# A change to a kernel

A Trainium2 kernel in Tile for eight cores. Each change is traced through the code before it is run; then its result is given, and at the end why.

## The inputs

From the reference program:

~~~python
D_MODEL = 1024
BATCH = 1
SEQ = 256
DEPTH = 2
HEAD_DIM = 64
FOX_HEADS = 8
SB_HEADS = 8
DIFF_HEADS = 4
DIFF_VDIM = 2 * HEAD_DIM
FOX_WIDTH = FOX_HEADS * HEAD_DIM
SB_WIDTH = SB_HEADS * HEAD_DIM
DIFF_QK_WIDTH = DIFF_HEADS * 2 * HEAD_DIM
DIFF_V_WIDTH = DIFF_HEADS * DIFF_VDIM
BRANCH_WIDTH = 512
N_BRANCHES = 3
Q_BLOCK = 128
FFN_DIM = 3584
N_EXPERTS = 8
TOP_K = 2
RMS_EPS = 1e-6
ALIBI_MAX_BIAS = 8.0
N_DENSE = (DEPTH + 1) // 2
N_MOE = DEPTH // 2
SPLIT_SIZES = (FOX_WIDTH, FOX_WIDTH, FOX_WIDTH, FOX_HEADS,
               SB_WIDTH, SB_WIDTH, SB_WIDTH,
               DIFF_QK_WIDTH, DIFF_QK_WIDTH, DIFF_V_WIDTH,
               N_BRANCHES * D_MODEL)
IN_DIM = sum(SPLIT_SIZES)
kernel_name = 'hybrid_fox_stickbreak_diffattn_moe_block'
_drawn_inputs = setup_float32
def setup_float32(seed: int = 0) -> dict:
    key = jax.random.key(0)
    ks = jax.random.split(key, 20)
    f32 = jnp.float32
    def nrm(k, shape, s):
        return jax.random.normal(k, shape, f32) * s
    return {
        'x': nrm(ks[0], (BATCH, SEQ, D_MODEL), 1.0),
        'c': nrm(ks[1], (BATCH, D_MODEL), 1.0),
        'w_ada': nrm(ks[2], (DEPTH, 2, D_MODEL, 3 * D_MODEL), D_MODEL ** -0.5),
        'b_ada': nrm(ks[3], (DEPTH, 2, 3 * D_MODEL), 0.01),
        'norm_g': 1.0 + nrm(ks[4], (DEPTH, 4, D_MODEL), 0.02),
        'w_in': nrm(ks[5], (DEPTH, D_MODEL, IN_DIM), D_MODEL ** -0.5),
        'fox_f_bias': 2.0 + nrm(ks[6], (DEPTH, FOX_HEADS), 0.5),
        'diff_lambda': nrm(ks[7], (DEPTH, 4, HEAD_DIM), 0.1),
        'diff_subln_g': 1.0 + nrm(ks[8], (DEPTH, DIFF_VDIM), 0.02),
        'w_branch': nrm(ks[9], (DEPTH, N_BRANCHES, BRANCH_WIDTH, D_MODEL), BRANCH_WIDTH ** -0.5),
        'w_out': nrm(ks[10], (DEPTH, D_MODEL, D_MODEL), D_MODEL ** -0.5),
        'ffn_w_gate': nrm(ks[11], (N_DENSE, D_MODEL, FFN_DIM), D_MODEL ** -0.5),
        'ffn_w_up': nrm(ks[12], (N_DENSE, D_MODEL, FFN_DIM), D_MODEL ** -0.5),
        'ffn_w_down': nrm(ks[13], (N_DENSE, FFN_DIM, D_MODEL), FFN_DIM ** -0.5),
        'moe_router': nrm(ks[14], (N_MOE, D_MODEL, N_EXPERTS), D_MODEL ** -0.5),
        'moe_w_gate': nrm(ks[15], (N_MOE, N_EXPERTS, D_MODEL, FFN_DIM), D_MODEL ** -0.5),
        'moe_w_up': nrm(ks[16], (N_MOE, N_EXPERTS, D_MODEL, FFN_DIM), D_MODEL ** -0.5),
        'moe_w_down': nrm(ks[17], (N_MOE, N_EXPERTS, FFN_DIM, D_MODEL), FFN_DIM ** -0.5),
    }
def setup_float32(seed=0):
    import zlib
    import numpy as np
    out = dict(_drawn_inputs(seed))
    spreads = {}
    factors = {}
    for name, (base, spread) in spreads.items():
        noise = np.random.default_rng([zlib.crc32(name.encode()), seed]).standard_normal(out[name].shape)
        drawn = base * np.exp(spread * noise) if base else spread * noise
        out[name] = __import__('jax').numpy.asarray(drawn.astype(out[name].dtype))
    for name, factor in factors.items():
        out[name] = (out[name] * factor).astype(out[name].dtype)
    return out
def setup_inputs():
    return {k: jnp.asarray(v).astype(jnp.bfloat16) for k, v in setup_float32(0).items()}
~~~

## The kernel

This version passes the check below. Parts that the changes do not touch are left out, as marked.

~~~python
import math
from concourse import mybir
import concourse.bass as bass
from concourse.masks import make_identity
BF = mybir.dt.bfloat16
HF = mybir.dt.float16
F32 = mybir.dt.float32
AF = mybir.ActivationFunctionType
OP = mybir.AluOpType
AX = mybir.AxisListType
C8 = ("core_a", "core_b", "hbm")
G = [list(range(8))]
D = 1024
S = 256
NEG = -60000.0
FT = [0, 128, 256, 320]
I32 = mybir.dt.int32
U32 = mybir.dt.uint32
ET = mybir.EngineType
def input_shard_spec():
    return {
        "w_out": (None, C8, None),
# ... lines 23 to 32 left out
def kernel(tc, ins, outs):
    nc = tc.nc
    out = outs[0]
    pid_sp = nc.sync.partition_id()
    pid_dve = nc.vector.partition_id()
    last = []
    LIMIT = 3.3
    def wload(o, i):
        n = 1
        for d in o.shape:
            n *= d
        cost = 2 * n * (2 if o.shape[-1] < 256 else 1) / 330e3
        ins_ = nc.sync.dma_start(out=o, in_=i)
        tot = cost
        for q in range(len(last) - 1, -1, -1):
            if tot + last[q][1] > LIMIT:
                tc.add_manual_dep(ins_.ins, last[q][0].ins.name,
                                  mybir.DependencyInfo(mybir.DependencyClass.Sync, mybir.DependencyReason.DATA), reason="pace")
                break
            tot += last[q][1]
        last.append((ins_, cost))
        return ins_
    def after(a, b):
        tc.add_manual_dep(a.ins, b.ins.name,
                          mybir.DependencyInfo(mybir.DependencyClass.NoSync, mybir.DependencyReason.DATA), reason="order")
    PE, ACT, DVE = nc.tensor, nc.scalar, nc.vector
    WA, WB = 0, 0
    act = ACT.activation
    def table(f):
        ACT.preload_act_table(f)
    def exp_table():
        ACT.preload_act_table_set("natural_log_exp_and_others")
    with tc.sbuf_pool(name="const", bufs=1) as cp, tc.sbuf_pool(name="wgt", bufs=1) as wp, \
# ... lines 66 to 68 left out
        crow = cp.tile([8, 128], BF, name="crow")
        nc.sync.dma_start(out=crow[:], in_=ins["c"].rearrange("o (k p) -> (o k) p", p=128))
        prow = cp.tile([128, 128], BF, name="prow")
        DVE.memset(prow[:], 0.0)
        ACT.dma_start(out=prow[8:72, :], in_=ins["norm_g"].rearrange("l n (k p) -> (l n k) p", p=128))
        ACT.dma_start(out=prow[72:84, :], in_=ins["b_ada"].rearrange("l h (t p) -> (l h t) p", p=128))
        ACT.dma_start(out=prow[84:86, :], in_=ins["diff_subln_g"][:, :])
        dlam = cp.tile([128, 2, 4, 64], BF, name="dlam")
        ACT.dma_start(out=dlam[:], in_=ins["diff_lambda"].rearrange("l a b -> (l a b)").unsqueeze(0).broadcast_to([128, 512]).rearrange("p (l a b) -> p l a b", l=2, a=4))
        rout = cp.tile([128, 8, 8], BF, name="rout")
        ACT.dma_start(out=rout[:], in_=ins["moe_router"][0].rearrange("(k p) e -> p k e", p=128))
        exp_table()
        x_sb = ap.tile([128, 2, D], BF, name="x_sb", tag="yr")
        for t in range(2):
            wload(x_sb[:, t], ins["x"][0].rearrange("(t p) d -> p t d", p=128)[:, t])
        def slot(nm):
            return wp.tile([128, 12288], BF, name=nm, tag="big", bufs=5)
        wada = {}
        adas = slot("adas")
        def load_ada(l, h):
            t = adas[:, 3072 * (2 * l + h):3072 * (2 * l + h) + 3072].rearrange("p (k f) -> p k f", k=8)
            src = ins["w_ada"][l, h].rearrange("(k p) f -> p k f", p=128)
            for q in range(4):
                wload(t[:, 2 * q:2 * q + 2], src[:, 2 * q:2 * q + 2])
            wada[l, h] = t
        load_ada(0, 0)
        xo = ap.tile([32, D], BF, name="xo", tag="at")
        nc.sync.dma_start(out=xo[:], in_=ins["x"][0, bass.ds(pid_sp * 32, 32), :])
        fb = cp.tile([128, 2], BF, name="fb")
        for l in range(2):
            nc.sync.dma_start(out=fb[:, l:l + 1], in_=ins["fox_f_bias"][l, bass.ds(pid_sp, 1)].unsqueeze(0).broadcast_to([128, 1]))
        identb = cp.tile([128, 128], BF, name="identb")
        make_identity(nc, identb[:])
        ident = cp.tile([128, 128], HF, name="ident")
        make_identity(nc, ident[:])
        def const(name, dt, v, n=128):
            t = cp.tile([128, n], dt, name=name)
            DVE.memset(t[:], v)
            return t
        def sel(t, step, op, fill, base, cm):
            nc.gpsimd.affine_select(out=t[:], in_=t[:], pattern=[[step, t.shape[-1]]], compare_op=op, fill=fill, base=base, channel_multiplier=cm)
        eps = const("eps", F32, 1e-6, 1)
        ones = const("ones", HF, 1.0)
        twos = const("twos", BF, 2.0)
# ... lines 113 to 118 left out
        big = ap.tile([128, 384], F32, name="big", tag="gm")
        DVE.memset(big[:], 0.0)
        sgs = [ap.tile([128, 256], BF, name=f"sgs{i}") for i in range(2)]
        ats = [ap.tile([128, 256], BF, name=f"ats{i}") for i in range(5)]
# ... lines 123 to 126 left out
        sl = ap.tile([128, 4, 256], F32, name="sl", tag="oe")
# ... lines 128 to 133 left out
        iota = cp.tile([128, 512], HF, name="iota")
        nc.gpsimd.iota(iota[:], pattern=[[1, 512]], base=1, channel_multiplier=0, allow_small_or_imprecise_dtypes=True)
        iota8 = cp.tile([128, 8], F32, name="iota8")
        nc.gpsimd.iota(iota8[:], pattern=[[1, 8]], base=0, channel_multiplier=0, allow_small_or_imprecise_dtypes=True)
        def warm(n, w=512):
            if n:
                t = pp.tile([128, 512], F32, name="warm", tag="bank0")
                for _ in range(n):
                    PE.matmul(t[:, 0:w], ident[:], iotaz[:, 0:w], start=True, stop=True)
        W = {}
        def load_mixer(l):
            wi = ins["w_in"][l].rearrange("(k p) f -> p k f", p=128)
            hdp = pid_sp // 2
            sl_ = slot(f"mix{l}")
            o = [0]
            def part(n, k):
                o[0] += n
                return sl_[:, o[0] - n:o[0]].rearrange("p (k f) -> p k f", k=k)
            t2 = part(3072, 8)
            t1 = part(3072, 8)
            t3 = part(3072, 8)
            tb = part(1024, 8)
            tb2 = part(512, 4)
            to = part(1024, 1)[:, 0, :]
            tf = part(8, 8)
            wload(tf, wi[:, :, bass.ds(pid_sp + 1536, 1)])
            def dpart(j, b):
                for q in range(2):
                    wload(t2[:, 4 * q:4 * q + 4, 128 * j:128 * j + 128], wi[:, 4 * q:4 * q + 4, bass.ds(hdp * 128 + b, 128)])
            def hpart(j, b):
                wload(t1[:, :, 64 * j:64 * j + 64], wi[:, :, bass.ds(pid_sp * 64 + b, 64)])
            dpart(0, 3080)
            dpart(1, 3592)
            for j, b in enumerate([0, 1544, 512, 2056]):
                hpart(j, b)
            dpart(2, 4104)
            hpart(4, 1024)
            hpart(5, 2568)
            for j in range(3):
                for q in range(2):
                    wload(t3[:, 4 * q:4 * q + 4, 128 * j:128 * j + 128], wi[:, 4 * q:4 * q + 4, bass.ds(pid_sp * 128 + 4616 + 1024 * j, 128)])
            wload(tb[0:64], ins["w_branch"][l, 0].rearrange("(r p) f -> p r f", p=64))
            wload(tb[64:128], ins["w_branch"][l, 1].rearrange("(r p) f -> p r f", p=64))
            wload(tb2, ins["w_branch"][l, 2].rearrange("(r p) f -> p r f", p=128))
            wload(to, ins["w_out"][l])
            W[l] = (t1, t2, tf, t3, tb, tb2, to)
        def load_ffn(gsrc, usrc, dsrc, nm, clear=False):
            sl_ = slot(f"ffn{nm}")
            t = sl_[:, 0:7168].rearrange("p (k j f) -> p k j f", k=8, j=2)
            g = gsrc.rearrange("(k p) f -> p k f", p=128)
            u = usrc.rearrange("(k p) f -> p k f", p=128)
            for q in range(4):
                wload(t[:, 2 * q:2 * q + 2, 0, :], g[:, 2 * q:2 * q + 2, :])
                wload(t[:, 2 * q:2 * q + 2, 1, :], u[:, 2 * q:2 * q + 2, :])
            d = sl_[:, 7168:7168 + 4096].rearrange("p (k f) -> p k f", k=4)
            if clear:
                DVE.memset(d[0:64, 3, :], 0.0)
            ds_ = dsrc[0:384].rearrange("(k p) f -> p k f", p=128)
            for q in range(3):
                wload(d[:, q:q + 1, :], ds_[:, q:q + 1, :])
            wload(d[64:128, 3, :], dsrc[384:448, :])
            return t, d
        load_mixer(0)
        for (l, h) in [(0, 1), (1, 0), (1, 1)]:
            load_ada(l, h)
        pc_ = pp.tile([128, 1024], BF, name="ppar", tag="bank5")
        PE.transpose(pc_[:, 0:8], crow[:], identb[0:8, 0:8])
        c_sb = cp.tile([128, 8], F32, name="c_sb")
        DVE.tensor_copy(c_sb[:], pc_[:, 0:8])
        cs = cp.tile([128, 8], F32, name="cs")
# ... lines 204 to 207 left out
        csil = cp.tile([128, 8, 2], BF, name="csil")
        DVE.tensor_copy(csil[:, :, 0], cs[:])
        DVE.tensor_tensor(csil[:, :, 1], cs[:], csil[:, :, 0], op=OP.subtract)
        ppar2 = pp.tile([128, 1024], BF, name="ppar2", tag="bank6")
        PE.transpose(ppar2[:, 0:128], prow[:], identb[:])
        par = cp.tile([128, 128], F32, name="par")
# ... lines 214 to 217 left out
        identf = cp.tile([8, 8], F32, name="identf")
        DVE.tensor_copy(identf[:], ident[0:8, 0:8])
        iotaz = cp.tile([128, 512], BF, name="iotaz")
        DVE.memset(iotaz[:], 0.0)
        def ada_mm(ps, i, l, h):
            w = wada[l, h]
            for t in range(3):
                for k in range(8):
                    PE.matmul(ps[:, 6 * i + 2 * t:6 * i + 2 * t + 2], w[:, k, 128 * t:128 * t + 128], csil[:, k, :], start=(k == 0), stop=(k == 7))
        def gather(dst, src, pattern, **kw):
            with tc.collective(replica_groups=G, shared_outs=[dst], sems=1) as cc:
                (r,) = cc.sems
                n = cc.remote_dma_broadcast_einops(dst, src, remote_sem=r, **{kw.get("kind", "repeat"): pattern})
                cc.wait_inc(r, n, acquire=[dst])
        mods = {}
        ss = cp.tile([128, 2], F32, name="ss")
        rs0 = cp.tile([128, 2], F32, name="rs0")
        junk = ap.tile([128, D], F32, name="junk", tag="P")
        xh = ap.tile([128, 2, D], HF, name="xh", tag="yb")
# ... lines 237 to 241 left out
        psa = pp.tile([128, 512], F32, name="ada00", tag="bank7")
        ada_mm(psa, 0, 0, 0)
        ar = cp.tile([128, 3], F32, name="adar00")
        DVE.tensor_reduce(ar[:], psa[:, 0:6].rearrange("p (t a) -> p t a", a=2), axis=AX.X, op=OP.add)
        m0 = cp.tile([128, 3], F32, name="m0")
        DVE.tensor_tensor(m0[:], ar[:], bada[:, 0, :], op=OP.add)
        M0 = cp.tile([128, 24], F32, name="M0")
        gather(M0[:].rearrange("p (r t) -> p r t", t=3), m0[:], "R p t -> S p R t")
        mods[0, 0] = M0[:]
        pxt = [pp.tile([128, 4, 256], HF, name=f"xt{k}", tag=f"bank{k}") for k in range(2)]
# ... lines 252 to 254 left out
        half = DVE.snap(pid_dve % 2)
# ... lines 256 to 258 left out
        mb = cp.tile([128, 256], HF, name="mb")
        DVE.tensor_tensor(mb[:], big[:, bass.ds(128 - half * 128, 256)], sl[:].rearrange("p a b -> p (a b)")[:, bass.ds(hd * 256, 256)], op=OP.add)
        def prep(l, h):
            m = mods[l, h]
            A = cp.tile([128, 8], F32, name=f"A{l}{h}")
            DVE.tensor_scalar_add(A[:], m[:, 8:16], 1.0)
            DVE.tensor_tensor(A[:], A[:], gall[:, l, 2 * h, :], op=OP.mult)
            GG = cp.tile([128, 8], F32, name=f"GG{l}{h}")
            DVE.tensor_tensor(GG[:], m[:, 16:24], gall[:, l, 2 * h + 1, :], op=OP.mult)
            return A, m[:, 0:8], GG
        mp = {(0, 0): prep(0, 0)}
        nlam = cp.tile([128, 2], F32, name="nlam")
        for l in range(2):
            lam_init = 0.8 - 0.6 * math.exp(-0.3 * l)
            pr = sp.tile([128, 2, 64], F32, name="pr")
            dv = dlam[:, l].rearrange("p (a b) f -> p a b f", b=2)
            DVE.tensor_tensor(pr[:], dv[:, :, 0, :], dv[:, :, 1, :], op=OP.mult)
            s2 = sp.tile([128, 2], F32, name="s2")
            DVE.tensor_reduce(s2[:], pr[:], axis=AX.X, op=OP.add)
            act(s2[:], s2[:], AF.Exp)
            DVE.tensor_tensor(nlam[:, l:l + 1], s2[:, 1:2], s2[:, 0:1], op=OP.subtract)
            DVE.tensor_scalar_add(nlam[:, l:l + 1], nlam[:, l:l + 1], -lam_init)
        hT = ap.tile([128, 8, S], HF, name="hT0", tag="hev", bufs=2)
        A, B, _ = mp[0, 0]
# ... lines 283 to 288 left out
        nfb = cp.tile([128, 2], F32, name="nfb")
        DVE.tensor_scalar_mul(nfb[:], fb[:], -1.0)
        xT = cp.tile([128, 8, 32], F32, name="xT")
        sxx = cp.tile([128, 32], F32, name="sxx")
        msm = cp.tile([128, 3, 3], F32, name="msm")
        M3 = cp.tile([128, 3, 24], F32, name="M3")
        rout32 = cp.tile([128, 8, 8], F32, name="rout32")
        def small_setup():
            pt = pp.tile([128, 1024], BF, name="xot", tag="bank6")
            for k in range(8):
                PE.transpose(pt[:, 32 * k:32 * k + 32], xo[:, 128 * k:128 * k + 128], identb[0:32, 0:32])
            DVE.tensor_copy(xT[:].rearrange("p k t -> p (k t)"), pt[:, 0:256])
            own_squares()
            DVE.tensor_copy(rout32[:], rout[:])
        def own_squares():
            sq = sp.tile([128, 8, 32], BF, name="sqx")
            act(sq[:], xT[:], AF.Square)
            st = pp.tile([128, 512], F32, name="stx", tag="bank7")
            for k in range(8):
                PE.matmul(st[:, 0:32], ones[:], sq[:, k, :], start=(k == 0), stop=(k == 7))
            DVE.tensor_copy(sxx[:], st[:, 0:32])
        def later_mods():
            ps = pp.tile([128, 512], F32, name="adas", tag="bank7")
            for i, (l, h) in enumerate([(0, 1), (1, 0), (1, 1)]):
                ada_mm(ps, i, l, h)
            r = cp.tile([128, 9], F32, name="adarr")
            DVE.tensor_reduce(r[:], ps[:, 0:18].rearrange("p (t a) -> p t a", a=2), axis=AX.X, op=OP.add)
            DVE.tensor_tensor(msm[:].rearrange("p a t -> p (a t)"), r[:], bada[:, 1:4, :].rearrange("p a t -> p (a t)"), op=OP.add)
            MM = cp.tile([128, 8, 9], F32, name="MM")
            gather(MM[:], msm[:].rearrange("p a t -> p (a t)"), "R p t -> S p R t")
            return MM
        def later_prep(MM):
            DVE.tensor_copy(M3[:].rearrange("p a (r t) -> p a r t", t=3), MM[:].rearrange("p r (a t) -> p a r t", t=3))
            for i, (l, h) in enumerate([(0, 1), (1, 0), (1, 1)]):
                mods[l, h] = M3[:, i, :]
                mp[l, h] = prep(l, h)
        def bk(v):
            return v.unsqueeze(2).broadcast_to([128, 8, 32])
        def bt(v):
            return v.unsqueeze(1).broadcast_to([128, 8, 32])
        def rsqrt_ms(o, i):
            act(o, i, AF.Ln, scale=1.0 / D, bias=eps[:])
            act(o, o, AF.Exp, scale=-0.5)
        def chain(yps, l, h, nxt, MM=None, warms=(0, 0)):
            y3 = yps.rearrange("p (k t) -> p k t", t=32)
            sqy = sp.tile([128, 8, 32], BF, name="sqy")
            act(sqy[:], y3, AF.Square)
            yg = sp.tile([128, 8, 32], F32, name="yg")
            DVE.tensor_tensor(yg[:], y3, bk(mp[l, h][2][:]), op=OP.mult)
            st = pp.tile([128, 512], F32, name="st", tag="bank7")
            for k in range(8):
                PE.matmul(st[:, 0:32], ones[:], sqy[:, k, :], start=(k == 0), stop=(k == 7))
            r = sp.tile([128, 32], F32, name="rstd")
            if nxt is not None:
                xy = sp.tile([128, 8, 32], BF, name="xy")
                DVE.tensor_tensor(xy[:], xT[:], yg[:], op=OP.mult)
                sgg = sp.tile([128, 8, 32], BF, name="sgg")
                act(sgg[:], yg[:], AF.Square)
                for k in range(8):
                    PE.matmul(st[:, 32:64], ones[:], sgg[:, k, :], start=(k == 0), stop=(k == 7))
                for k in range(8):
                    PE.matmul(st[:, 64:96], twos[:], xy[:, k, :], start=(k == 0), stop=(k == 7))
            rsqrt_ms(r[:], st[:, 0:32])
            if nxt is None:
                DVE.tensor_tensor(yg[:], yg[:], bt(r[:]), op=OP.mult)
                DVE.tensor_tensor(xT[:], xT[:], yg[:], op=OP.add)
                return
            early = MM is None
            xa = sp.tile([128, 8, 32], F32, name="xa")
            ya_ = sp.tile([128, 8, 32], F32, name="yga")
            if early:
                A, B, _ = mp[nxt]
                DVE.tensor_tensor(xa[:], xT[:], bk(A[:]), op=OP.mult)
                DVE.tensor_tensor(ya_[:], yg[:], bk(A[:]), op=OP.mult)
            q = sp.tile([128, 32], F32, name="qs")
            DVE.tensor_tensor(q[:], st[:, 32:64], r[:], op=OP.mult)
            DVE.tensor_tensor(q[:], q[:], st[:, 64:96], op=OP.add)
            DVE.tensor_tensor(q[:], q[:], r[:], op=OP.mult)
            DVE.tensor_tensor(q[:], q[:], sxx[:], op=OP.add)
            r2 = sp.tile([128, 32], F32, name="rstd2")
            rsqrt_ms(r2[:], q[:])
# ... lines 370 to 372 left out
            else:
# ... lines 374 to 376 left out
                A, B, _ = mp[nxt]
                DVE.tensor_tensor(xa[:], xT[:], bk(A[:]), op=OP.mult)
            DVE.tensor_tensor(xa[:], xa[:], bt(r2[:]), op=OP.mult)
            hm = sp.tile([128, 8, 32], HF, name="hm")
            DVE.tensor_tensor(hm[:], xa[:], bk(B), op=OP.add)
            ev = ap.tile([128, 8, S], HF, name="hev", tag="hev", bufs=2)
            gather(ev[:].rearrange("p k (r t) -> p k r t", t=32), hm[:], "R p k t -> S p k R t")
            lga = None
            if nxt == (1, 1):
                hm32 = sp.tile([128, 8, 32], F32, name="hm32", tag="yga")
                DVE.tensor_tensor(hm32[:], xa[:], bk(B), op=OP.add)
                pl = pp.tile([128, 512], F32, name="pl", tag="bank3")
                for k in range(8):
                    PE.matmul(pl[0:8, 0:32], rout32[:, k, :], hm32[:, k, :], start=(k == 0), stop=(k == 7))
                lgo = sp.tile([8, 32], F32, name="lgo")
                DVE.tensor_copy(lgo[:], pl[0:8, 0:32])
                lga = sp.tile([8, 8, 32], F32, name="lga")
                gather(lga[:], lgo[:], "R p t -> S p R t")
            if early:
                DVE.tensor_tensor(yg[:], yg[:], bt(r[:]), op=OP.mult)
                DVE.tensor_tensor(xT[:], xT[:], yg[:], op=OP.add)
            if nxt != (1, 1):
                own_squares()
            warm(warms[1])
            return ev, lga
        def reduce_y(yacc, between=None, warms=0):
            yb = ap.tile([128, 8, 8, 32], HF, name="yb")
            for i in range(4):
                eng = DVE.tensor_copy if i % 2 == 0 else ACT.copy
                eng(yb[:].rearrange("p s k t -> p k s t")[:, 2 * i:2 * i + 2], yacc[i][:].rearrange("p (k s t) -> p k s t", k=2, t=32))
            yr = ap.tile([128, 8, 256], HF, name="yr")
            gather(yr[:], yb[:].rearrange("p s k t -> p s (k t)"), "R p S f -> S p R f", kind="rearrange")
            res = between() if between is not None else None
            warm(warms)
            py = pp.tile([128, 512], F32, name="pyr", tag="bank6")
            for r in range(8):
                PE.matmul(py[:, 0:256], ident[:], yr[:, r, :], start=(r == 0), stop=(r == 7))
            return py[:, 0:256], res
        def accs():
            return [pp.tile([128, 512], F32, name=f"yacc{i}", tag=f"bank{2 + i}") for i in range(4)]
        pid_pe = PE.partition_id()
        half_pe = PE.snap(pid_pe % 2)
        def mixer(l, hT, fill=None):
            t1, t2, tf, t3, tb, tb2, to = W[l]
            lam_init = 0.8 - 0.6 * math.exp(-0.3 * l)
            def bank(b, name, dt=F32):
                return pp.tile([128, 512 if dt == F32 else 1024], dt, name=name, tag=f"bank{b}")
            def acc(o, lhs, rhs):
                for k in range(8):
                    PE.matmul(o, lhs(k), rhs(k), start=(k == 0), stop=(k == 7))
            def mm(o, a, b, start=False, stop=False):
                PE.matmul(o, a, b, start=start, stop=stop, skip_group_check=True)
            def hk(k):
                return hT[:, k, :]
            pf = bank(7, "pf")
            for t in range(2):
                acc(pf[:, t:t + 1], lambda k: hT[:, k, 128 * t:128 * t + 128], lambda k: tf[:, k, :])
            pd = bank(2, "pd")
            acc(pd[:, 0:128], lambda k: t2[:, k, 0:128], lambda k: hT[:, k, bass.ds(half_pe * 128, 128)])
            f1 = sp.tile([128, 2], F32, name="f1")
            DVE.tensor_scalar(f1[:], pf[:, 0:2], -1.0, nfb[:, l:l + 1], op0=OP.mult, op1=OP.add)
            f2 = sp.tile([128, 2], F32, name="f2")
            act(f2[:], f1[:], AF.Abs)
            act(f2[:], f2[:], AF.Exp, scale=-1.0)
            act(f2[:], f2[:], AF.Ln, bias=1.0)
            sf = sp.tile([128, 2], F32, name="sf")
            DVE.scalar_tensor_tensor(sf[:], f1[:], 0.0, f2[:], op0=OP.max, op1=OP.add)
            sfh = sp.tile([128, 2, 2], HF, name="sfh")
            DVE.tensor_copy(sfh[:, 0, :], sf[:])
            DVE.tensor_tensor(sfh[:, 1, :], sf[:], sfh[:, 0, :], op=OP.subtract)
            nsf = sp.tile([128, 4, 128], HF, name="nsf")
            DVE.tensor_copy(nsf[:], sfh[:].rearrange("p a t -> p (a t)").unsqueeze(2).broadcast_to([128, 4, 128]))
            dq = sp.tile([128, 128], HF, name="dq")
            DVE.tensor_scalar_mul(dq[:], pd[:, 0:128], 0.125)
            acc(pd[:, 256:512], lambda k: t2[:, k, 128:256], hk)
            dk = sp.tile([128, 256], HF, name="dk")
            ACT.copy(dk[:], pd[:, 256:512])
            pq = bank(0, "pq")
            acc(pq[:, 0:256], lambda k: t1[:, k, 0:128], hk)
            qT = sp.tile([128, 256], HF, name="qT")
# ... lines 457 to 462 left out
            mx = sp.tile([128, 4], F32, name="mx")
            sm = sp.tile([128, 4], F32, name="sm")
            rc = sp.tile([128, 4], F32, name="rc")
            pde = sp.tile([128, 2, 256], HF, name="pde")
# ... lines 467 to 469 left out
            kT = sp.tile([128, 256], HF, name="kT")
# ... lines 471 to 477 left out
            dgd = sp.tile([128, 2, 128], HF, name="dgd")
# ... lines 479 to 495 left out
            az = sp.tile([128, 384], F32, name="az")
# ... lines 497 to 508 left out
            vd = sp.tile([128, 2, 128], HF, name="vd")
            DVE.tensor_copy(vd[:].rearrange("p a b -> p (a b)"), pv[:, 0:256])
            eTd = sp.tile([128, 256], HF, name="eTd")
            DVE.tensor_copy(eTd[:], pTd[:, 0:256])
            acc(pvs[:, 128:256], lambda k: hT[:, k, 128:256], lambda k: t1[:, k, 256:384])
            spz = sp.tile([128, 384], F32, name="spz")
            DVE.scalar_tensor_tensor(spz[:], pz[:, 0:384], 0.0, az[:], op0=OP.max, op1=OP.add)
            pe = sp.tile([128, 384], HF, name="pe")
# ... lines 517 to 524 left out
            vs = sp.tile([128, 2, 128], HF, name="vs")
            ACT.copy(vs[:].rearrange("p a b -> p (a b)"), pvs[:, 0:256])
            DVE.reciprocal(rc[:, 0:2], sm[:, 0:2])
            dgf = sp.tile([128, 2, 128], HF, name="dgf")
            for j in range(2):
                DVE.tensor_scalar_mul(dgf[:, j, :], ident[:], rc[:, j:j + 1])
            dsq = sp.tile([128, 128], F32, name="dsq")
            dss = sp.tile([128, 1], F32, name="dss")
# ... lines 533 to 539 left out
            ae = sp.tile([128, 384], HF, name="ae")
            act(ae[:], pz[:, 0:384], AF.Exp)
            table(AF.Sigmoid)
            eT = sp.tile([128, 384], HF, name="eT")
            DVE.tensor_copy(eT[:], pTf[:, 0:384])
            odn = sp.tile([128, 128], HF, name="odn")
# ... lines 546 to 553 left out
            od = sp.tile([128, 128], HF, name="od")
            DVE.tensor_scalar(od[:], pot[:, 0:128], subgf[:, l:l + 1], 1.0 - lam_init, op0=OP.mult, op1=OP.mult)
            oex = ap.tile([128, 3072], HF, name="oex", tag="oe")
            oed = oex[:, 0:1024].rearrange("p (r f) -> p r f", r=8)
            oe = oex[:, 1024:3072].rearrange("p (r f) -> p r f", r=8)
            gather(oed, od[:], "R p f -> S p R f")
            osl = sp.tile([128, 256], HF, name="osl")
            DVE.tensor_copy(osl[:], po[:, 0:256])
            gather(oe, osl[:], "R p f -> S p R f")
            pgA = bank(0, "pgA")
            pgB = bank(7, "pgB")
            gm = ap.tile([128, 1536], F32, name="gm", tag="gm")
# ... lines 566 to 586 left out
            mb_ = sp.tile([128, 256], HF, name="mgb")
# ... lines 588 to 593 left out
        ya = mixer(0, hT, small_setup)
        load_mixer(1)
        moew = [load_ffn(ins["moe_w_gate"][0, e], ins["moe_w_up"][0, e], ins["moe_w_down"][0, e], f"m{e}", clear=e == 0) for e in range(8)]
        py, MM = reduce_y(ya, later_mods)
        hh, _ = chain(py, 0, 0, (0, 1), MM, warms=(0, WB))
        table(AF.Silu)
        ya = accs()
        at = ap.tile([128, 4, S], HF, name="at", tag="at")
        wt, wd = ffnw
        def fdown(f):
            p0 = 64 if f == 3 else 0
            for j in range(8):
                PE.matmul(ya[j // 2][:, 256 * (j % 2):256 * (j % 2) + 256], wd[p0:128, f, 128 * j:128 * j + 128], at[p0:128, f, :],
                          start=(f == 0 and j % 2 == 0), stop=(f == 3), skip_group_check=True)
        for f in range(4):
            pg = pp.tile([128, 512], F32, name="pgu", tag=f"bank{f % 2}")
# ... lines 610 to 612 left out
            sg = sp.tile([128, 256], F32, name="sg", bufs=2)
# ... lines 614 to 618 left out
        exp_table()
        py, _ = reduce_y(ya, warms=WA)
        hT, _ = chain(py, 0, 1, (1, 0), warms=(0, WB))
        ya = mixer(1, hT)
        py, _ = reduce_y(ya, warms=WA)
        hh, lga = chain(py, 1, 0, (1, 1), warms=(0, WB))
        gu = [pp.tile([128, 512], F32, name=f"gu{i}", tag=f"bank{i}") for i in range(2)]
        for i in range(2):
            DVE.memset(gu[i][:], 0.0)
        for e in range(1, 5):
            nc.gpsimd.memset(moew[e][1][0:64, 3, :], 0.0)
        hTok = ap.tile([128, 2, D], HF, name="hTok", tag="yr")
        for t in range(2):
            ptk = pp.tile([128, 1024], HF, name="ptk", tag=f"bank{6 + t}")
# ... lines 633 to 636 left out
        prt = pp.tile([128, 512], F32, name="prt", tag="bank2")
# ... lines 638 to 640 left out
        lg = sp.tile([128, 2, 8], F32, name="lg")
        DVE.tensor_copy(lg[:].rearrange("p a b -> p (a b)"), prt[:, 0:16])
        m8 = sp.tile([128, 2, 8], F32, name="m8")
        mi = sp.tile([128, 2, 8], U32, name="mi")
# ... lines 645 to 647 left out
        z2 = sp.tile([128, 2], F32, name="z2")
# ... lines 649 to 651 left out
        mf = sp.tile([128, 2, 2], F32, name="mf")
        DVE.tensor_copy(mf[:], mi[:, :, 0:2])
        iob = iota8[:].unsqueeze(1).broadcast_to([128, 2, 8])
        isk = [sp.tile([128, 2, 8], HF, name=f"is{a}") for a in range(2)]
        for a in range(2):
            DVE.tensor_tensor(isk[a][:], iob, mf[:, :, a:a + 1].broadcast_to([128, 2, 8]), op=OP.is_equal)
        mk = sp.tile([128, 2, 8], HF, name="mk")
        DVE.tensor_tensor(mk[:], isk[0][:], isk[1][:], op=OP.add)
        pos = pp.tile([128, 512], F32, name="pos", tag="bank3")
# ... lines 661 to 665 left out
        ci = sp.tile([1, 8], I32, name="ci")
        DVE.tensor_scalar_max(ci[:], pos[0:1, 16:24], 1.0)
        slot1 = sp.tile([128, 2, 8], F32, name="slot1")
# ... lines 669 to 673 left out
        P = ap.tile([128, 8, 2, 256], BF, name="P", tag="P")
        def onehot(e):
            for t in range(2):
                DVE.tensor_scalar(P[:, e, t, :], iota[:, 0:256], slot1[:, t, e:e + 1], None, op0=OP.is_equal)
        onehot(0)
        _, cnt[ET.DVE] = nc.values_load_multi_w_load_instructions(ci[0:1, :], engines=[ET.DVE], min_val=1, max_val=256, skip_runtime_bounds_check_because=why)
        def shapes(e):
            c = cnt[ET.PE][e]
            PE.move_shape([PE.shape_register(e)], [[(1, c)]])
            c = cnt[ET.Activation][e]
            ACT.move_shape([ACT.shape_register(e), ACT.shape_register(8 + e)], [[(1, c)], [(1, c), (256, 2)]])
            c = cnt[ET.DVE][e]
            DVE.move_shape([DVE.shape_register(e)], [[(1, c), (256, 2)]])
        def dmm(e, o, w, r, **k):
            g = PE.shape_register(e)
            PE.matmul(o.shape_from_register(g), w, r.shape_from_register(g), skip_group_check=True, **k)
        hTg = {}
        def gather_e(e, h_):
            if h_ == 0:
                shapes(e)
                hTg[e] = ap.tile([128, 8, 256], BF, name="hTg", tag="hTg", bufs=2)
            for q in range(2):
                gp = pp.tile([128, 512], F32, name="gp", tag=f"bank{6 + q}")
# ... lines 697 to 711 left out
        w12 = sp.tile([128, 2, 2], F32, name="w12")
        wd_ = sp.tile([128, 2], F32, name="wden")
# ... lines 714 to 716 left out
        ca = sp.tile([128, 16], F32, name="ca")
        cb = sp.tile([128, 16], F32, name="cbb")
# ... lines 719 to 724 left out
        oi = sp.tile([1, 8], I32, name="oi")
        DVE.tensor_scalar_min(oi[:], cb[0:1, 7:15], 512.0)
        _, off = nc.values_load_multi_w_load_instructions(oi[0:1, :], engines=[ET.Activation, ET.DVE], min_val=0, max_val=512, skip_runtime_bounds_check_because="clamped to 512 above")
        pse = sp.tile([128, 2, 8], F32, name="pse")
        DVE.scalar_tensor_tensor(pse[:], pos[:, 0:16].rearrange("p (a b) -> p a b", a=2), 1.0, cb[:, 7:15].unsqueeze(1).broadcast_to([128, 2, 8]), op0=OP.add, op1=OP.add)
        ps12 = sp.tile([128, 2, 2], F32, name="ps12")
        for a in range(2):
            pm = sp.tile([128, 2, 8], F32, name="pm")
# ... lines 733 to 735 left out
        Cmb = ap.tile([128, 4, 256], HF, name="Cmb", tag="hev", bufs=2)
        pcx = []
        def combine_cols(t):
            if t == 0:
                pcx.append(ap.tile([128, 2, 2, 512], HF, name="pc", tag="yb"))
            pc = pcx[0][:, t]
            for a in range(2):
                DVE.tensor_scalar(pc[:, a, :], iota[:], ps12[:, a, t:t + 1], w12[:, a, t:t + 1], op0=OP.is_equal, op1=OP.mult)
            DVE.tensor_tensor(pc[:, 0, :], pc[:, 0, :], pc[:, 1, :], op=OP.add)
        def combine_rows():
            pcs = pp.tile([128, 1024], HF, name="pcs", tag="bank6")
            for t in range(2):
                for s_ in range(4):
                    PE.transpose(pcs[:, 256 * s_ + 128 * t:256 * s_ + 128 * t + 128], pcx[0][:, t, 0, 128 * s_:128 * s_ + 128], ident[:])
            ACT.copy(Cmb[:].rearrange("p a b -> p (a b)"), pcs[:])
        yT = [ap.tile([128, 4, 768], HF, name=f"yT{i}", tag=["oe", "gm"][i]) for i in range(2)]
        ya = accs()
        def gateup(e, f):
            i = (4 * e + f) % 2
            for j in range(2):
                for k in range(8):
                    dmm(e, gu[i][:, 256 * j:256 * j + 256], moew[e][0][:, k, j, FT[f]:FT[f] + 128], hTg[e][:, k, :], start=(k == 0), stop=(k == 7))
            g = ACT.shape_register(e)
            act(sgs[i][:].shape_from_register(g), gu[i][:, 0:256].shape_from_register(g), AF.Silu)
            p0 = 64 if f == 3 else 0
            o = ats[3 + e % 2] if f == 3 else ats[f]
            DVE.tensor_tensor(o[p0:128, :], sgs[i][p0:128, :], gu[i][p0:128, 256:512], op=OP.mult)
        def down(e, f):
            r = ats[3 + e % 2] if f == 3 else ats[f]
            for j in range(8):
                dmm(e, ya[j // 2][:, 256 * (j % 2):256 * (j % 2) + 256], moew[e][1][:, f, 128 * j:128 * j + 128], r[:],
                    start=(f == 0 and j % 2 == 0), stop=(f == 3))
            if f == 3:
                for q in range(4):
                    o = yT[q // 2][:, 2 * (q % 2):2 * (q % 2) + 2, bass.ds(off[e], 256)]
                    (DVE.tensor_copy if q < 2 else nc.scalar.copy)(o, ya[q][:].rearrange("p (a b) -> p a b", a=2))
        for q in range(4):
            ACT.copy(ya[q][:], iotaz[:])
        for i in range(32):
# ... lines 775 to 784 left out
            if i in (8, 12, 16):
                nc.gpsimd.memset(moew[5 + i // 4 - 2][1][0:64, 3, :], 0.0)
# ... lines 787 to 790 left out
        ya = accs()
        yS = ap.tile([128, 4, D], HF, name="yS", tag="P")
        def slots_to_rows(s_):
            pt = pp.tile([128, 1024], HF, name="yst", tag=f"bank{[0, 1, 6, 7][s_]}")
            for j in range(8):
                PE.transpose(pt[:, 128 * j:128 * j + 128], yT[j // 4][:, j % 4, 128 * s_:128 * s_ + 128], ident[:])
            for q in range(2):
                (DVE.tensor_copy if q == 0 else ACT.copy)(yS[:, s_, 512 * q:512 * q + 512], pt[:, 512 * q:512 * q + 512])
        def to_tokens(s_):
            for j in range(8):
                PE.matmul(ya[j // 2][:, 256 * (j % 2):256 * (j % 2) + 256], yS[:, s_, 128 * j:128 * j + 128], Cmb[:, s_, :],
                          start=(s_ == 0 and j % 2 == 0), stop=(s_ == 3), skip_group_check=True)
        for s_ in range(3):
# ... lines 804 to 806 left out
        for s_ in range(1, 4):
            to_tokens(s_)
        exp_table()
        py, _ = reduce_y(ya, warms=WA)
        chain(py, 1, 1, None)
        xb = sp.tile([128, 8, 32], BF, name="xb")
        DVE.tensor_copy(xb[:], xT[:])
        po = pp.tile([128, 1024], BF, name="pout", tag="bank0")
# ... lines 815 to 817 left out
        ob = sp.tile([128, 256], BF, name="ob")
        DVE.tensor_copy(ob[:], po[:, 0:256])
        oall = ap.tile([128, 8, 256], BF, name="oall", tag="hev", bufs=2)
# ... lines 821 to 825 left out
~~~

## The check

Each version is built for the chip and then run in the instruction-level simulator with its race detector on. The run must end, and the outputs must be finite and agree with the reference within bounds. A version can fail by a data race, a semaphore race, a deadlock, NaN or inf, wrong values, a read of memory that it has not written, or a refusal by the build. The simulator fills memory that was never written with NaN and refuses most reads of bytes that still belong to an earlier tile. Tile gives a tile its slot at its first write; tiles of one tag take their slots in the order in which the code first writes them, while other ready work may be reordered; a deadlock over slots is found when the kernel is built.

## Change 1, to the kernel above

~~~diff
--- before.py
+++ after.py
@@ -56,7 +56,7 @@
         tc.add_manual_dep(a.ins, b.ins.name,
                           mybir.DependencyInfo(mybir.DependencyClass.NoSync, mybir.DependencyReason.DATA), reason="order")
     PE, ACT, DVE = nc.tensor, nc.scalar, nc.vector
-    WA, WB = 0, 0
+    WA, WB, WC = 8, 10, 4
     act = ACT.activation
     def table(f):
         ACT.preload_act_table(f)
@@ -70,13 +70,8 @@
         nc.sync.dma_start(out=crow[:], in_=ins["c"].rearrange("o (k p) -> (o k) p", p=128))
         prow = cp.tile([128, 128], BF, name="prow")
         DVE.memset(prow[:], 0.0)
-        ACT.dma_start(out=prow[8:72, :], in_=ins["norm_g"].rearrange("l n (k p) -> (l n k) p", p=128))
-        ACT.dma_start(out=prow[72:84, :], in_=ins["b_ada"].rearrange("l h (t p) -> (l h t) p", p=128))
-        ACT.dma_start(out=prow[84:86, :], in_=ins["diff_subln_g"][:, :])
         dlam = cp.tile([128, 2, 4, 64], BF, name="dlam")
-        ACT.dma_start(out=dlam[:], in_=ins["diff_lambda"].rearrange("l a b -> (l a b)").unsqueeze(0).broadcast_to([128, 512]).rearrange("p (l a b) -> p l a b", l=2, a=4))
         rout = cp.tile([128, 8, 8], BF, name="rout")
-        ACT.dma_start(out=rout[:], in_=ins["moe_router"][0].rearrange("(k p) e -> p k e", p=128))
         exp_table()
         x_sb = ap.tile([128, 2, D], BF, name="x_sb", tag="yr")
         for t in range(2):
@@ -92,8 +87,10 @@
                 wload(t[:, 2 * q:2 * q + 2], src[:, 2 * q:2 * q + 2])
             wada[l, h] = t
         load_ada(0, 0)
+        nc.sync.dma_start(out=prow[8:72, :], in_=ins["norm_g"].rearrange("l n (k p) -> (l n k) p", p=128))
+        nc.sync.dma_start(out=prow[72:84, :], in_=ins["b_ada"].rearrange("l h (t p) -> (l h t) p", p=128))
+        nc.sync.dma_start(out=prow[84:86, :], in_=ins["diff_subln_g"][:, :])
         xo = ap.tile([32, D], BF, name="xo", tag="at")
-        nc.sync.dma_start(out=xo[:], in_=ins["x"][0, bass.ds(pid_sp * 32, 32), :])
         fb = cp.tile([128, 2], BF, name="fb")
         for l in range(2):
             nc.sync.dma_start(out=fb[:, l:l + 1], in_=ins["fox_f_bias"][l, bass.ds(pid_sp, 1)].unsqueeze(0).broadcast_to([128, 1]))
@@ -187,13 +184,14 @@
                 wload(t[:, 2 * q:2 * q + 2, 1, :], u[:, 2 * q:2 * q + 2, :])
             d = sl_[:, 7168:7168 + 4096].rearrange("p (k f) -> p k f", k=4)
             if clear:
-                DVE.memset(d[0:64, 3, :], 0.0)
+                nc.gpsimd.memset(d[0:64, 3, :], 0.0)
             ds_ = dsrc[0:384].rearrange("(k p) f -> p k f", p=128)
             for q in range(3):
                 wload(d[:, q:q + 1, :], ds_[:, q:q + 1, :])
             wload(d[64:128, 3, :], dsrc[384:448, :])
             return t, d
         load_mixer(0)
+        nc.sync.dma_start(out=xo[:], in_=ins["x"][0, bass.ds(pid_sp * 32, 32), :])
         for (l, h) in [(0, 1), (1, 0), (1, 1)]:
             load_ada(l, h)
         pc_ = pp.tile([128, 1024], BF, name="ppar", tag="bank5")
@@ -224,11 +222,15 @@
             for t in range(3):
                 for k in range(8):
                     PE.matmul(ps[:, 6 * i + 2 * t:6 * i + 2 * t + 2], w[:, k, 128 * t:128 * t + 128], csil[:, k, :], start=(k == 0), stop=(k == 7))
-        def gather(dst, src, pattern, **kw):
-            with tc.collective(replica_groups=G, shared_outs=[dst], sems=1) as cc:
-                (r,) = cc.sems
-                n = cc.remote_dma_broadcast_einops(dst, src, remote_sem=r, **{kw.get("kind", "repeat"): pattern})
-                cc.wait_inc(r, n, acquire=[dst])
+        def exchange(*parts):
+            dsts = [p[0] for p in parts]
+            with tc.collective(replica_groups=G, shared_outs=dsts, sems=len(parts)) as cc:
+                sems = list(cc.sems)
+                inc = [cc.remote_dma_broadcast_einops(d, s_, remote_sem=r, **{kind: pat}) for (d, s_, kind, pat), r in zip(parts, sems)]
+                for d, r, n in zip(dsts, sems, inc):
+                    cc.wait_inc(r, n, acquire=[d])
+        def gather(dst, src, pattern):
+            exchange((dst, src, "repeat", pattern))
         mods = {}
         ss = cp.tile([128, 2], F32, name="ss")
         rs0 = cp.tile([128, 2], F32, name="rs0")
@@ -268,16 +270,6 @@
             return A, m[:, 0:8], GG
         mp = {(0, 0): prep(0, 0)}
         nlam = cp.tile([128, 2], F32, name="nlam")
-        for l in range(2):
-            lam_init = 0.8 - 0.6 * math.exp(-0.3 * l)
-            pr = sp.tile([128, 2, 64], F32, name="pr")
-            dv = dlam[:, l].rearrange("p (a b) f -> p a b f", b=2)
-            DVE.tensor_tensor(pr[:], dv[:, :, 0, :], dv[:, :, 1, :], op=OP.mult)
-            s2 = sp.tile([128, 2], F32, name="s2")
-            DVE.tensor_reduce(s2[:], pr[:], axis=AX.X, op=OP.add)
-            act(s2[:], s2[:], AF.Exp)
-            DVE.tensor_tensor(nlam[:, l:l + 1], s2[:, 1:2], s2[:, 0:1], op=OP.subtract)
-            DVE.tensor_scalar_add(nlam[:, l:l + 1], nlam[:, l:l + 1], -lam_init)
         hT = ap.tile([128, 8, S], HF, name="hT0", tag="hev", bufs=2)
         A, B, _ = mp[0, 0]
         for k in range(8):
@@ -288,6 +280,8 @@
                 act(hT[:, k, :], src, AF.Identity, scale=A[:, k:k + 1], bias=B[:, k:k + 1])
         nfb = cp.tile([128, 2], F32, name="nfb")
         DVE.tensor_scalar_mul(nfb[:], fb[:], -1.0)
+        ACT.dma_start(out=dlam[:], in_=ins["diff_lambda"].rearrange("l a b -> (l a b)").unsqueeze(0).broadcast_to([128, 512]).rearrange("p (l a b) -> p l a b", l=2, a=4))
+        ACT.dma_start(out=rout[:], in_=ins["moe_router"][0].rearrange("(k p) e -> p k e", p=128))
         xT = cp.tile([128, 8, 32], F32, name="xT")
         sxx = cp.tile([128, 32], F32, name="sxx")
         msm = cp.tile([128, 3, 3], F32, name="msm")
@@ -315,8 +309,7 @@
             DVE.tensor_reduce(r[:], ps[:, 0:18].rearrange("p (t a) -> p t a", a=2), axis=AX.X, op=OP.add)
             DVE.tensor_tensor(msm[:].rearrange("p a t -> p (a t)"), r[:], bada[:, 1:4, :].rearrange("p a t -> p (a t)"), op=OP.add)
             MM = cp.tile([128, 8, 9], F32, name="MM")
-            gather(MM[:], msm[:].rearrange("p a t -> p (a t)"), "R p t -> S p R t")
-            return MM
+            return MM, (MM[:], msm[:].rearrange("p a t -> p (a t)"), "repeat", "R p t -> S p R t")
         def later_prep(MM):
             DVE.tensor_copy(M3[:].rearrange("p a (r t) -> p a r t", t=3), MM[:].rearrange("p r (a t) -> p a r t", t=3))
             for i, (l, h) in enumerate([(0, 1), (1, 0), (1, 1)]):
@@ -343,13 +336,15 @@
                 xy = sp.tile([128, 8, 32], BF, name="xy")
                 DVE.tensor_tensor(xy[:], xT[:], yg[:], op=OP.mult)
                 sgg = sp.tile([128, 8, 32], BF, name="sgg")
+                rsqrt_ms(r[:], st[:, 0:32])
                 act(sgg[:], yg[:], AF.Square)
+                st2 = pp.tile([128, 512], F32, name="st2", tag="bank1")
                 for k in range(8):
-                    PE.matmul(st[:, 32:64], ones[:], sgg[:, k, :], start=(k == 0), stop=(k == 7))
+                    PE.matmul(st2[:, 32:64], ones[:], sgg[:, k, :], start=(k == 0), stop=(k == 7))
                 for k in range(8):
-                    PE.matmul(st[:, 64:96], twos[:], xy[:, k, :], start=(k == 0), stop=(k == 7))
-            rsqrt_ms(r[:], st[:, 0:32])
+                    PE.matmul(st2[:, 64:96], twos[:], xy[:, k, :], start=(k == 0), stop=(k == 7))
             if nxt is None:
+                rsqrt_ms(r[:], st[:, 0:32])
                 DVE.tensor_tensor(yg[:], yg[:], bt(r[:]), op=OP.mult)
                 DVE.tensor_tensor(xT[:], xT[:], yg[:], op=OP.add)
                 return
@@ -361,8 +356,8 @@
                 DVE.tensor_tensor(xa[:], xT[:], bk(A[:]), op=OP.mult)
                 DVE.tensor_tensor(ya_[:], yg[:], bk(A[:]), op=OP.mult)
             q = sp.tile([128, 32], F32, name="qs")
-            DVE.tensor_tensor(q[:], st[:, 32:64], r[:], op=OP.mult)
-            DVE.tensor_tensor(q[:], q[:], st[:, 64:96], op=OP.add)
+            DVE.tensor_tensor(q[:], st2[:, 32:64], r[:], op=OP.mult)
+            DVE.tensor_tensor(q[:], q[:], st2[:, 64:96], op=OP.add)
             DVE.tensor_tensor(q[:], q[:], r[:], op=OP.mult)
             DVE.tensor_tensor(q[:], q[:], sxx[:], op=OP.add)
             r2 = sp.tile([128, 32], F32, name="rstd2")
@@ -380,7 +375,7 @@
             hm = sp.tile([128, 8, 32], HF, name="hm")
             DVE.tensor_tensor(hm[:], xa[:], bk(B), op=OP.add)
             ev = ap.tile([128, 8, S], HF, name="hev", tag="hev", bufs=2)
-            gather(ev[:].rearrange("p k (r t) -> p k r t", t=32), hm[:], "R p k t -> S p k R t")
+            parts = [(ev[:].rearrange("p k (r t) -> p k r t", t=32), hm[:], "repeat", "R p k t -> S p k R t")]
             lga = None
             if nxt == (1, 1):
                 hm32 = sp.tile([128, 8, 32], F32, name="hm32", tag="yga")
@@ -391,13 +386,15 @@
                 lgo = sp.tile([8, 32], F32, name="lgo")
                 DVE.tensor_copy(lgo[:], pl[0:8, 0:32])
                 lga = sp.tile([8, 8, 32], F32, name="lga")
-                gather(lga[:], lgo[:], "R p t -> S p R t")
+                parts.append((lga[:], lgo[:], "repeat", "R p t -> S p R t"))
+            exchange(*parts)
             if early:
                 DVE.tensor_tensor(yg[:], yg[:], bt(r[:]), op=OP.mult)
                 DVE.tensor_tensor(xT[:], xT[:], yg[:], op=OP.add)
+            warm(warms[1])
             if nxt != (1, 1):
                 own_squares()
-            warm(warms[1])
+                warm(warms[0])
             return ev, lga
         def reduce_y(yacc, between=None, warms=0):
             yb = ap.tile([128, 8, 8, 32], HF, name="yb")
@@ -405,8 +402,12 @@
                 eng = DVE.tensor_copy if i % 2 == 0 else ACT.copy
                 eng(yb[:].rearrange("p s k t -> p k s t")[:, 2 * i:2 * i + 2], yacc[i][:].rearrange("p (k s t) -> p k s t", k=2, t=32))
             yr = ap.tile([128, 8, 256], HF, name="yr")
-            gather(yr[:], yb[:].rearrange("p s k t -> p s (k t)"), "R p S f -> S p R f", kind="rearrange")
-            res = between() if between is not None else None
+            parts = [(yr[:], yb[:].rearrange("p s k t -> p s (k t)"), "rearrange", "R p S f -> S p R f")]
+            res = None
+            if between is not None:
+                res, part = between()
+                parts.append(part)
+            exchange(*parts)
             warm(warms)
             py = pp.tile([128, 512], F32, name="pyr", tag="bank6")
             for r in range(8):
@@ -414,8 +415,17 @@
             return py[:, 0:256], res
         def accs():
             return [pp.tile([128, 512], F32, name=f"yacc{i}", tag=f"bank{2 + i}") for i in range(4)]
-        pid_pe = PE.partition_id()
-        half_pe = PE.snap(pid_pe % 2)
+        def lambdas():
+            for l in range(2):
+                lam_init = 0.8 - 0.6 * math.exp(-0.3 * l)
+                pr = sp.tile([128, 2, 64], F32, name="pr")
+                dv = dlam[:, l].rearrange("p (a b) f -> p a b f", b=2)
+                DVE.tensor_tensor(pr[:], dv[:, :, 0, :], dv[:, :, 1, :], op=OP.mult)
+                s2 = sp.tile([128, 2], F32, name="s2")
+                DVE.tensor_reduce(s2[:], pr[:], axis=AX.X, op=OP.add)
+                act(s2[:], s2[:], AF.Exp)
+                DVE.tensor_tensor(nlam[:, l:l + 1], s2[:, 1:2], s2[:, 0:1], op=OP.subtract)
+                DVE.tensor_scalar_add(nlam[:, l:l + 1], nlam[:, l:l + 1], -lam_init)
         def mixer(l, hT, fill=None):
             t1, t2, tf, t3, tb, tb2, to = W[l]
             lam_init = 0.8 - 0.6 * math.exp(-0.3 * l)
@@ -432,7 +442,7 @@
             for t in range(2):
                 acc(pf[:, t:t + 1], lambda k: hT[:, k, 128 * t:128 * t + 128], lambda k: tf[:, k, :])
             pd = bank(2, "pd")
-            acc(pd[:, 0:128], lambda k: t2[:, k, 0:128], lambda k: hT[:, k, bass.ds(half_pe * 128, 128)])
+            acc(pd[:, 0:256], lambda k: t2[:, k, 0:128], hk)
             f1 = sp.tile([128, 2], F32, name="f1")
             DVE.tensor_scalar(f1[:], pf[:, 0:2], -1.0, nfb[:, l:l + 1], op0=OP.mult, op1=OP.add)
             f2 = sp.tile([128, 2], F32, name="f2")
@@ -446,8 +456,10 @@
             DVE.tensor_tensor(sfh[:, 1, :], sf[:], sfh[:, 0, :], op=OP.subtract)
             nsf = sp.tile([128, 4, 128], HF, name="nsf")
             DVE.tensor_copy(nsf[:], sfh[:].rearrange("p a t -> p (a t)").unsqueeze(2).broadcast_to([128, 4, 128]))
+            if l == 0:
+                lambdas()
             dq = sp.tile([128, 128], HF, name="dq")
-            DVE.tensor_scalar_mul(dq[:], pd[:, 0:128], 0.125)
+            DVE.tensor_scalar_mul(dq[:], pd[:, bass.ds(half * 128, 128)], 0.125)
             acc(pd[:, 256:512], lambda k: t2[:, k, 128:256], hk)
             dk = sp.tile([128, 256], HF, name="dk")
             ACT.copy(dk[:], pd[:, 256:512])
@@ -556,10 +568,9 @@
             oex = ap.tile([128, 3072], HF, name="oex", tag="oe")
             oed = oex[:, 0:1024].rearrange("p (r f) -> p r f", r=8)
             oe = oex[:, 1024:3072].rearrange("p (r f) -> p r f", r=8)
-            gather(oed, od[:], "R p f -> S p R f")
             osl = sp.tile([128, 256], HF, name="osl")
             DVE.tensor_copy(osl[:], po[:, 0:256])
-            gather(oe, osl[:], "R p f -> S p R f")
+            exchange((oed, od[:], "repeat", "R p f -> S p R f"), (oe, osl[:], "repeat", "R p f -> S p R f"))
             pgA = bank(0, "pgA")
             pgB = bank(7, "pgB")
             gm = ap.tile([128, 1536], F32, name="gm", tag="gm")
@@ -594,8 +605,8 @@
         ya = mixer(0, hT, small_setup)
         load_mixer(1)
         moew = [load_ffn(ins["moe_w_gate"][0, e], ins["moe_w_up"][0, e], ins["moe_w_down"][0, e], f"m{e}", clear=e == 0) for e in range(8)]
-        py, MM = reduce_y(ya, later_mods)
-        hh, _ = chain(py, 0, 0, (0, 1), MM, warms=(0, WB))
+        py, MM = reduce_y(ya, later_mods, warms=4)
+        hh, _ = chain(py, 0, 0, (0, 1), MM, warms=(3, WB))
         table(AF.Silu)
         ya = accs()
         at = ap.tile([128, 4, S], HF, name="at", tag="at")
@@ -618,15 +629,17 @@
         fdown(3)
         exp_table()
         py, _ = reduce_y(ya, warms=WA)
-        hT, _ = chain(py, 0, 1, (1, 0), warms=(0, WB))
+        hT, _ = chain(py, 0, 1, (1, 0), warms=(3, WB))
         ya = mixer(1, hT)
         py, _ = reduce_y(ya, warms=WA)
-        hh, lga = chain(py, 1, 0, (1, 1), warms=(0, WB))
+        hh, lga = chain(py, 1, 0, (1, 1), warms=(3, WB))
+        warm(WC)
+        def clear(e):
+            DVE.memset(moew[e][1][0:64, 3, :], 0.0)
         gu = [pp.tile([128, 512], F32, name=f"gu{i}", tag=f"bank{i}") for i in range(2)]
         for i in range(2):
             DVE.memset(gu[i][:], 0.0)
-        for e in range(1, 5):
-            nc.gpsimd.memset(moew[e][1][0:64, 3, :], 0.0)
+        clear(1)
         hTok = ap.tile([128, 2, D], HF, name="hTok", tag="yr")
         for t in range(2):
             ptk = pp.tile([128, 1024], HF, name="ptk", tag=f"bank{6 + t}")
@@ -782,8 +795,8 @@
                 combine_cols(i // 4 - 2)
             if i == 15:
                 combine_rows()
-            if i in (8, 12, 16):
-                nc.gpsimd.memset(moew[5 + i // 4 - 2][1][0:64, 3, :], 0.0)
+            if f == 3 and e + 2 < 8:
+                clear(e + 2)
             if i >= 2:
                 down(*divmod(i - 2, 4))
         down(7, 2)
~~~

### Trace

1. Hunks in order.
   - `WA, WB, WC = 8, 10, 4`: `warm` now emits matmuls into tag `bank0`.
   - ACT DMAs of `prow`, `dlam` and `rout` leave the head. `prow` goes to SP after `load_ada(0, 0)`; `xo` goes after `load_mixer(0)`.
   - `load_ffn`'s clear moves from DVE to GpSimd.
   - `gather` becomes `exchange` with one semaphore per part.
   - The `nlam` loop moves to `lambdas()`; `dlam`/`rout` DMAs now follow `hT0`.
   - `later_mods` returns its part.
   - `chain`: `st2` in `bank1`, earlier `rsqrt_ms`, merged `ev`/`lga`, warms.
   - `reduce_y`: merged `yr`/`MM`.
   - `half_pe` removed; `pd[:, 0:256]` computed, DVE slices with `half`.
   - `oed`/`oe` merged.
   - `clear(e)` on DVE replaces the GpSimd memsets of `moew[1..7]`.

2. Is `warm` legal now that it runs? `PE.matmul(t[:, 0:w], ident[:], iotaz[:, 0:w], start=True, stop=True)` has an fp16 stationary operand, a bf16 moving operand and 512 fp32 outputs, which is 2 KiB, one bank. Neither operand is fp32, and `ones` (HF) against `sq` (BF) is the same mix in a printed matmul that already runs. `iotaz` is zeroed by `DVE.memset(iotaz[:], 0.0)` before the first call in `reduce_y`. Nothing reads the tile, and each matmul has `start=True`, so nothing stale matters.

3. Can `bank0` block? In layer 0 the order is `pgA`, warm(4), warm(10), warm(3), `pgu` for f=0. After the FFN it is `pgu` for f=2, warm(8), warm(10), warm(3), then `pq`. Before the MoE: warm(8), warm(10), warm(4), `gu0`. At the end: `yst` for s_=0, warm(8), `pout`. `pgA`'s readers are partly left out, but they are inside `mixer`, whose result `reduce_y` consumes. Every earlier owner is finished with by code that does not depend on the later warm, so no slot cycle forms. Tile's waits keep DVE's `gu0` memset behind the PE writes.

4. Do the moved input loads still precede their readers? `prow` is memset, then rows 8:72, 72:84 and 84:86 arrive by DMA, all in code before `PE.transpose(ppar2[:, 0:128], prow[:], ...)`. `xo` is written after `load_mixer(0)` and read in `small_setup`; the tag `at` is next used by `at` after the first chain. `rout` is written before `rout32` is copied in `small_setup`. `dlam` is written before `lambdas()`. Different queues are ordered by Tile's semaphores, not by position. Closed.

5. Is `nlam` written before use? `if l == 0: lambdas()` fills both columns, l=0 and l=1, ahead of `dq` in the first mixer. Its readers are left out; no printed line between the old loop and this call reads it. The printed order supports any use in later mixer stages, and `lam_init` there stays a separate local. Its `Exp` is in the set selected by `exp_table()`.

6. `exchange` with two parts: can one wait be met by the other part's increments? `sems=len(parts)`, and the zip gives broadcast 0 semaphore 0 and broadcast 1 semaphore 1; each `wait_inc(r, n, acquire=[d])` pairs the same destination, semaphore and count. For `reduce_y` these are `yr` and `MM`; for `chain`, `ev` and `lga`; for the mixer, columns 0:1024 and 1024:3072 of `oex`, which are disjoint. Both destinations are in `shared_outs`. The sources `msm`, `lgo` and `osl` are all traced before the call. This avoids the shared-semaphore hazard that the Trainium skill's DMA page warns about, where increments of one transfer can satisfy another's wait.

7. Does waiting for `between()` first make a cycle? `later_mods` uses `adas`, `csil`, `bank7` and `bada`, none of which comes from `yr`. Its PE reads can release the `adas` slot for a later expert without needing the exchange. `res, part = between()` matches the new two-value return. Printed calls no longer pass `kind=` to `gather`; calls in the left-out tail cannot be inspected.

8. `chain`: `st[:, 0:32]` is complete after eight matmuls, then `rsqrt_ms` reads bank 7 while later groups go to `st2` in bank 1. Two groups share bank 1: columns 32:64 finish with `stop` at k=7 before columns 64:96 start. Clearing bits then leaves the first sum's data intact, as the PSUM page states. `q` reads columns 32:64 and 64:96 of `st2`, the bytes just written. With `nxt` None, `st2` is never named and `rsqrt_ms` is called in that branch. The next bank-1 owners are `pgu` f=1, a mixer bank, and `gu1`; `st2` is dead after `q`. `sxx` is read by `q` before `own_squares` replaces it; some `else` lines are left out but not altered.

9. `pd`: the first group now writes 0:256 fp32, the second 256:512, together exactly 2048 bytes. For half=0 DVE reads columns 0:128, for half=1 columns 128:256, equal to the former token slice. `half` is DVE's own snapped value, set before `mb`, so the engine matches its register. DVE may read PSUM, with one tensor input. `dq` and the second group touch the same bank from two engines; Tile serialises same-bank pairs. No printed line still uses `half_pe`.

10. Are all eight clears present? Expert 0: GpSimd in `load_ffn`, an SBUF target. Expert 1: `clear(1)`. In the loop, taking e,f as the pair for i (their assignment is left out, though `gateup` forms i as `4 * e + f`): i=3 clears 2, i=15 clears 5, i=23 clears 7; at i=27 `e + 2` is 8 and nothing happens. `down(2, 3)` runs at i=13, `down(5, 3)` at i=25, `down(7, 3)` after the loop's i=31. Each clear precedes its read, and the DMA fills only `d[64:128, 3]`, so no overlap arises.

11. Can a DVE clear stall on a slot? With `ffnw` counted third, the `big` tag's twelve tiles over five slots put m5 after m0, m6 after m1 and m7 after m2. m0's last read is `down(0, 3)` at i=5, before clear(5) at i=15; m1's is i=9, before i=19; m2's is i=13, before i=23. The PE work needed is all traced earlier, so DVE never waits on something behind itself. Clears 2 to 4 reuse slots of finished weights. First writes remain the weight DMAs, so tag order is unchanged.

12. Weighing: no printed access lacks a writer or an ordering, and no bank chain closes on itself. The riskiest new access is the two-destination exchange, closed by `zip(parts, sems)` together with `wait_inc(r, n, acquire=[d])`. Next is the late DVE clear, closed by i=4e+3 against its use at i=4(e+2)+5. Remaining doubt lies in left-out names, which the forecast does not rest on. The expectation is that the version passes.

Verdict before the run: it passes the check (chance of passing: 81 in 100).

### Result

The version passed the check.

## Why change 1 passed

A near version deadlocked:

~~~text
concourse.bass_interp.DeadlockException: Deadlock detected!
Tile ffnm5_770 (needed by I-771, InstDMACopy from kernel.py::45) is waiting for a slot of tag 'big' of pool 'wgt' (bufs=5); all of that tag's slots are held by ffnm0_704, ffnm1_718, ffnm2_731, ffnm3_744, ffnm4_757.
Tile warm_1650 (needed by I-1651, InstMatmult from kernel.py::139) is waiting for a slot of tag 'bank0' of pool 'ps' (bufs=1); all of that tag's slots are held by gu0_1645.
If the tiles on a line above must be live at the same time, raise bufs= for their tag or give some of them another tag.
[cut]
~~~

From that version to this one:

~~~diff
--- before.py
+++ after.py
@@ -634,4 +634,5 @@
         py, _ = reduce_y(ya, warms=WA)
         hh, lga = chain(py, 1, 0, (1, 1), warms=(3, WB))
+        warm(WC)
         def clear(e):
             DVE.memset(moew[e][1][0:64, 3, :], 0.0)
@@ -640,5 +641,4 @@
             DVE.memset(gu[i][:], 0.0)
         clear(1)
-        warm(WC)
         hTok = ap.tile([128, 2, D], HF, name="hTok", tag="yr")
         for t in range(2):
~~~

The place most easily broken is tag `bank0`, which has one slot. `warm(WC)` first writes a `bank0` tile named `warm`; `gu[0]` is another `bank0` tile, filled by `DVE.memset(gu[i][:], 0.0)` and then used by the expert matmuls until the last `gateup` with an even i.

Here `warm(WC)` stands right after `chain(py, 1, 0, (1, 1), ...)` and before the `gu` list. The code's order of first writes on `bank0` is therefore the earlier warms, this warm, then `gu0`. Nothing reads a warm tile, so it is released after its own four matmuls, and `gu0` can take the slot.

In the near version the call followed the `gu` memsets and `clear(1)`. The message says `warm_1650` "is waiting for a slot of tag 'bank0'", held by `gu0_1645`. `gu0` is freed only after the last `gateup` that uses it, which on the PE comes behind that warm matmul in the order of the code, and `tc.manual_schedule` holds the PE to that order, so the two wait on each other. The message prints the warm tile's wait on `gu0`; the place of the expert matmuls behind it is read from the code. The line for `ffnm5_770`, waiting on `ffnm0_704` through `ffnm4_757`, is likely the consequence: those weights are freed by expert matmuls that never finish.

The deciding rule, first writes of one tag in code order into a single slot while `tc.manual_schedule` keeps the PE in the order of the code, comes from Tile's stated behaviour, the kernel's code and the message, not from a page about the chip.

The trace in hindsight. The forecast was right. Step 3 decided it: it lists warm(4) directly before `gu0` on `bank0`, the order that the near version reversed. It argued that earlier owners are finished with, but did not say that a warm between the `gu0` memset and the last `gateup` that uses `gu0` could never get the slot. Recounts agree: m5 follows m0 in the five-slot `big` tag, clears fall at i=3, 15 and 23, and the two `pd` groups fill 2048 bytes. Steps resting on left-out lines or an assumption: 3 (readers of `pgA`), 5 (readers of `nlam`), 7 (other calls of `gather`), 8 (the mixer's bank 1 and the `else` lines), 9 (other uses of `half_pe`), 10 (`f` in the loop) and 11 (`ffnw` counted third). The pass settles the slot question, and that the whole kernel, left-out lines included, gives finite values within the bounds in the simulator; it settles nothing about the chip.

To carry over. When a filler tile is added under a single-slot tag, place its first write before that of any long-lived tile of the same tag whose release depends on work queued behind the filler.
